# A change to a kernel

A Trainium2 kernel in Tile. Each change is traced through the code before it is run; then its result is given, and at the end why.

## The inputs

From the reference program:

~~~python
D_MODEL = 2048
BATCH = 1
SEQ = 256
DEPTH = 1
D_RNN = 2048
RNN_BLOCKS = 16
RNN_BLOCK_W = D_RNN // RNN_BLOCKS
CONV_W = 4
LRU_C = 8.0
HEAD_DIM = 128
HEADS_PER_GROUP = 8
DILATED_GROUPS = ((128, 1), (512, 4), (2048, 16))
N_GROUPS = len(DILATED_GROUPS)
N_ATTN_HEADS = N_GROUPS * HEADS_PER_GROUP
D_QKV = N_ATTN_HEADS * HEAD_DIM
D_ATTN_OUT = HEADS_PER_GROUP * HEAD_DIM
ATTN_BLOCK = 128
ROPE_THETA = 500000.0
ROT_DIM = HEAD_DIM // 4
NORM_EPS = 1e-6
SPLIT_SIZES = (D_RNN, D_RNN, D_QKV, D_QKV, D_QKV, D_ATTN_OUT, D_MODEL, D_MODEL)
D_IN_TOTAL = 2 * D_RNN + 3 * D_QKV + D_ATTN_OUT + 2 * D_MODEL
kernel_name = "hybrid_rglru_dilated_attn_block"
_drawn_inputs = setup_inputs
def setup_inputs(seed: int = 0) -> dict:
    key = jax.random.key(seed)
    ks = jax.random.split(key, 16)
    f32 = jnp.float32
    nrm = lambda k, shape, scale: jax.random.normal(k, shape, f32) * scale
    u = jax.random.uniform(ks[8], (DEPTH, D_RNN), f32, 0.9, 0.999)
    s = u ** (1.0 / LRU_C)
    lru_lambda = jnp.log(s) - jnp.log1p(-s)
    return {
        "x": jax.random.normal(ks[0], (BATCH, SEQ, D_MODEL), f32),
        "ln_pre_g": 1.0 + nrm(ks[1], (DEPTH, D_MODEL), 0.02),
        "w_in": nrm(ks[2], (DEPTH, D_MODEL, D_IN_TOTAL), D_MODEL ** -0.5),
        "conv_w": nrm(ks[3], (DEPTH, CONV_W, D_RNN), CONV_W ** -0.5),
        "conv_b": nrm(ks[4], (DEPTH, D_RNN), 0.02),
        "w_rg": nrm(ks[5], (DEPTH, RNN_BLOCKS, RNN_BLOCK_W, RNN_BLOCK_W), RNN_BLOCK_W ** -0.5),
        "b_rg": nrm(ks[6], (DEPTH, D_RNN), 0.02),
        "w_ig": nrm(ks[7], (DEPTH, RNN_BLOCKS, RNN_BLOCK_W, RNN_BLOCK_W), RNN_BLOCK_W ** -0.5),
        "b_ig": nrm(ks[9], (DEPTH, D_RNN), 0.02),
        "lru_lambda": lru_lambda,
        "w_rnn_out": nrm(ks[10], (DEPTH, D_RNN, D_MODEL), D_RNN ** -0.5),
        "w_attn_out": nrm(ks[11], (DEPTH, D_ATTN_OUT, D_MODEL), D_ATTN_OUT ** -0.5),
        "w_o": nrm(ks[12], (DEPTH, D_MODEL, D_MODEL), D_MODEL ** -0.5),
        "ln_post_g": 1.0 + nrm(ks[13], (DEPTH, D_MODEL), 0.02),
    }
def setup_inputs(seed=0):
    import zlib
    import numpy as np
    out = dict(_drawn_inputs(seed))
    spreads = {}
    factors = {'b_rg': 8.0, 'b_ig': 8.0, 'ln_post_g': 3.925}
    for name, (base, spread) in spreads.items():
        noise = np.random.default_rng([zlib.crc32(name.encode()), seed]).standard_normal(out[name].shape)
        drawn = base * np.exp(spread * noise) if base else spread * noise
        out[name] = __import__('jax').numpy.asarray(drawn.astype(out[name].dtype))
    for name, factor in factors.items():
        out[name] = (out[name] * factor).astype(out[name].dtype)
    return out
~~~

## The kernel

This version passes the check below. Lines that stand in the diff are not repeated here, as marked.

~~~python
import math
from contextlib import ExitStack
import concourse.bass as bass
import concourse.tile as tile
from concourse import mybir
from concourse._compat import with_exitstack
F32 = mybir.dt.float32
F32R = mybir.dt.float32r
AF = mybir.ActivationFunctionType
ALU = mybir.AluOpType
AX = mybir.AxisListType
P = 128
D = 2048
S = 256
NK = D // P
GRP = 512
HD = 128
NH = 8
NG = 3
ROT = 32
EPS = 1e-6
SCALE = HD ** -0.5
OFF_RX = 0
OFF_RG = 2048
OFF_Q = 4096
OFF_K = OFF_Q + 3072
OFF_V = OFF_K + 3072
OFF_AG = OFF_V + 3072
OFF_GR = OFF_AG + 1024
OFF_GA = OFF_GR + 2048
CW, CB, BR, BI, LAM, GP = 0, 4, 5, 6, 7, 8
NPAR = 9
# ... lines 33 to 39 stand in the diff
                                          mybir.EngineType.Pool}))
    const = ctx.enter_context(tc.tile_pool(name="const", bufs=1))
    big = ctx.enter_context(tc.tile_pool(name="big", bufs=1))
    raw = ctx.enter_context(tc.tile_pool(name="raw", bufs=3))
    spl = ctx.enter_context(tc.tile_pool(name="spl", bufs=4))
# ... lines 45 to 73 stand in the diff
    def tick():
        now[0] += 1
        heavy = True
        for job in list(jobs):
            if job[0] <= now[0] and (heavy or job[2]):
                heavy = heavy and job[2]
                step(job)
    def step(job):
        try:
            d = next(job[1])
            job[2] = isinstance(d, float)
            job[0] = now[0] + int(d)
        except StopIteration:
            jobs.remove(job)
    def spawn(gen):
        job = [now[0], gen, False]
        jobs.append(job)
        step(job)
    def finish_jobs():
        while jobs:
            tick()
    ones = const.tile([P, P], F32, name="ones")
    nc.gpsimd.memset(ones, 1.0)
    first = const.tile([P, 1], F32, name="first")
    nc.scalar.activation(first, ones[:, 0:1], AF.Copy)
    warm = ps_aux.tile([P, GRP], F32, name="warm", tag="aux")
    for _ in range(WARM):
# ... lines 101 to 107 stand in the diff
            nc.sync.dma_start(par_sb, par)
# ... lines 109 to 129 stand in the diff
            c0 = g * 1024 + half * GRP
            plan += [(w_in, OFF_Q + c0, NK, f"q{g}{half}"), (w_in, OFF_K + c0, NK, f"k{g}{half}")]
        plan += [(w_in, OFF_V + g * 1024 + half * GRP, NK, f"v{g}{half}") for g in range(NG)]
        plan.append((w_in, OFF_AG + half * GRP, NK, f"ag{half}"))
    plan += [(w_in, OFF_GA + j * GRP, NK, f"ga{j}") for j in range(4)]
    for j in range(4):
        plan += [(w_in, OFF_RX + j * GRP, NK, f"rx{j}"), (w_in, OFF_RG + j * GRP, NK, f"rg{j}")]
        if j < 2:
            plan += [(w_attn_out, jj * GRP, 8, f"ao{jj}") for jj in (2 * j, 2 * j + 1)]
        elif j == 2:
            plan.append((w_in, OFF_GR, NK, "gr0"))
    plan += [(w_in, OFF_GR + j * GRP, NK, f"gr{j}") for j in range(1, 4)]
    plan += [(w_rnn_out, j * GRP, NK, f"ro{j}") for j in range(4)]
    plan += [(w_o, j * GRP, range(3), f"o{j}") for j in range(2)] + [(w_o, j * GRP, [3], f"o{j}") for j in range(2)]
    plan += [(w_o, j * GRP, NK, f"o{j}") for j in range(2, 4)]
    def raw_stream():
        first = True
        for w, col0, nk, tag in plan:
            for kq in range(nk // 4) if isinstance(nk, int) else nk:
                t = raw.tile([P, 4, GRP], F32, name=f"raw_{tag}_{kq}", tag="raw")
                n = 4 if not first else 1 if kq == 0 else 2
                xs = load_x(kq, n) if first else iter(())
                for k0 in range(0, 4, n):
                    if n > 1:
                        next(xs, None)
                    r0 = (kq * 4 + k0) * P
                    nc.sync.dma_start(t[:, k0:k0 + n, :], w[r0:r0 + n * P, col0:col0 + GRP]
                                      .rearrange("(k p) n -> p k n", p=P))
                    if n == 1:
                        next(xs)
                yield tag, kq * 4, n, t, xs
            first = False
    def weight_stream():
        raws, queue = raw_stream(), []
        while True:
            while len(queue) < 3:
                r = next(raws, None)
                if r is None:
                    break
                queue.append(r)
            if not queue:
                return
            tag, kk0, n, t, xs = queue[0]
            for k in range(0, 4, 2):
                h = spl.tile([P, 2, GRP], F32R, name=f"wh_{tag}_{kk0 + k}", tag="wh")
                l = spl.tile([P, 2, GRP], F32R, name=f"wl_{tag}_{kk0 + k}", tag="wl")
                m = min(n, 2)
                for i in range(0, 2, m):
                    if m == 2:
                        next(xs, None)
                    src = t[:, k + i:k + i + m, :]
                    nc.scalar.activation(h[:, i:i + m, :], src, AF.Copy)
                    nc.vector.tensor_tensor(l[:, i:i + m, :], src, h[:, i:i + m, :].bitcast(F32), op=ALU.subtract)
                    if m == 1:
                        next(xs)
                if k == 2:
                    queue.pop(0)
                    for r in raws:
                        queue.append(r)
                        break
                yield tag, kk0 + k, [(h[:, kk, :], l[:, kk, :]) for kk in range(2)]
    stream = weight_stream()
    ready = []
    def next_pair(tag):
        while len(ready) <= AHEAD:
            p = next(stream, None)
            if p is None:
                break
            ready.append(p)
        p = ready.pop(0)
        assert p[0] == tag
        return p[1], p[2]
    def mm_tok(acc, t, k, lh, ll, wh, wl, nk):
        ts = slice(t * P, (t + 1) * P)
        acc = acc[t] if isinstance(acc, list) else acc[:, t, :]
# ... lines 205 to 211 stand in the diff
            k0, pair = next_pair(tag)
# ... lines 213 to 256 stand in the diff
        lam = par_sb[:, LAM, :]
        e, z, z2, acc = (sp[:, i, :] for i in range(4))
        yield 3
        nc.vector.tensor_scalar(z, lam, -1.0, None, op0=ALU.mult)
        nc.vector.tensor_tensor(z, z, lam, op=ALU.max)
        nc.scalar.activation(e, z, AF.Exp, scale=-1.0)
        yield 1
        nc.vector.tensor_scalar(z, e, 2.0, None, op0=ALU.add)
        nc.vector.reciprocal(z, z)
        nc.vector.tensor_tensor(z, z, e, op=ALU.mult)
        nc.vector.tensor_tensor(z2, z, z, op=ALU.mult)
        nc.vector.tensor_scalar(acc, z2, 1.0 / 19, 1.0 / 17, op0=ALU.mult, op1=ALU.add)
        for n in (15, 13, 11, 9, 7, 5, 3, 1):
            nc.vector.tensor_tensor(acc, acc, z2, op=ALU.mult)
            nc.vector.tensor_scalar(acc, acc, 1.0 / n, None, op0=ALU.add)
            if n % 4 == 3:
                yield 2
        nc.vector.tensor_tensor(acc, acc, z, op=ALU.mult)
# ... lines 275 to 284 stand in the diff
        for i, w in enumerate((w_rg, w_ig)):
            nc.sync.dma_start(gw[:, i * 512:(i + 1) * 512].rearrange("p (n d) -> p n d", d=P),
# ... lines 287 to 303 stand in the diff
        yield 1
        xch, xcl = split(xc, f"xc{j}")
        yield 2
        rt, it = bigt(f"rt{j}"), bigt(f"it{j}")
        for c in range(4):
            if c:
                yield 1
            n = j * 4 + c
            cs = slice(c * S, (c + 1) * S)
            pg = ps_aux.tile([P, 2, S], F32, name=f"pg{n}", tag="aux")
            for i in range(2):
                ws = slice((i * 4 + c) * P, (i * 4 + c + 1) * P)
                nc.tensor.matmul(pg[:, i, :], gwh[:, ws], xch[:, cs], start=(i == 0), stop=False, skip_group_check=True)
                nc.tensor.matmul(pg[:, i, :], gwh[:, ws], xcl[:, cs], start=False, stop=False, skip_group_check=True)
# ... lines 318 to 324 stand in the diff
            if c == 2:
                yield 2
            n = j * 4 + c
# ... lines 328 to 334 stand in the diff
        nc.scalar.activation(th, th, AF.Sqrt, scale=-1.0)
        yield 2
        nc.vector.tensor_tensor(it, it, th, op=ALU.mult)
        yield 1
        h = bigt(f"h{j}")
        hsv[j] = h
        for c in range(4):
            cs = slice(c * S, (c + 1) * S)
# ... lines 343 to 363 stand in the diff
    qkv = {}
# ... lines 365 to 371 stand in the diff
            r = work.tile([P, 4, 4, 32], F32, name=f"{kind}r{g}{half}{t}", tag="rope")
            nc.scalar.activation(r.rearrange("p e h j -> p h e j"), acc[:, t, :].rearrange("p (h e j) -> p h e j", h=4, e=4),
                                 AF.Copy, scale=rstd[:, t:t + 1])
            m = work.tile([P, 2, 4, ROT], F32, name=f"{kind}m{g}{half}{t}", tag="ropem")
            rot = r[:, 0]
            cosb = trig_sb[:, t, 0, :].unsqueeze(1).to_broadcast([P, 4, ROT])
            nc.vector.tensor_tensor(m[:, 0], rot, cosb, op=ALU.mult)
            for o in range(2):
                sn = trig_sb[:, t, 1, o * hf:(o + 1) * hf].unsqueeze(1).to_broadcast([P, 4, hf])
# ... lines 381 to 394 stand in the diff
    def v_group(g, half, acc):
        v = bigt(f"v{g}{half}")
        v4 = v.rearrange("p (t h d) -> p t h d", t=2, d=HD)
        for t in range(2):
            nc.scalar.activation(v4[:, t].rearrange("p h d -> p (h d)"), acc[:, t, :], AF.Copy,
                                 scale=rstd[:, t:t + 1])
        qkv["v", g, half] = v4
    sgate = {}
    def attn_gate(half, acc):
        z = bigt(f"agz{half}")
        sg = bigt(f"ags{half}")
        z3, s3 = (a.rearrange("p (t n) -> p t n", n=GRP) for a in (z, sg))
        for t in range(2):
            nc.scalar.activation(z3[:, t], acc[:, t, :], AF.Copy, scale=rstd[:, t:t + 1])
            nc.scalar.activation(s3[:, t], acc[:, t, :], AF.Sigmoid, scale=rstd[:, t:t + 1])
        nc.vector.tensor_tensor(z, z, sg, op=ALU.mult)
        sgate[half] = z3
    prob, rden = {}, {}
    def scores(half, hh):
        h = half * 4 + hh
        while ("k", 2, half) not in qkv or ("q", 2, half) not in qkv:
            yield 1
        rden[h] = const.tile([P, 2, 4], F32, name=f"rd{h}")
        (qh, ql), (kh, kl) = qkv["q", 0, half], qkv["k", 0, half]
        exs = []
        for t in range(2):
            if t:
                yield 1
            ts = slice(t * P, (t + 1) * P)
            st = rden[h][:, t]
            ss = ps_aux.tile([P, GRP], F32, name=f"ss{h}{t}", tag="aux")
            nc.tensor.matmul(ss[:, :S], qh[:, hh, ts], kh[:, hh, :], start=True, stop=False)
            nc.tensor.matmul(ss[:, :S], qh[:, hh, ts], kl[:, hh, :], start=False, stop=False)
            nc.tensor.matmul(ss[:, :S], ql[:, hh, ts], kh[:, hh, :], start=False, stop=True)
            for g in (1, 2):
                nc.tensor.matmul(ss[:, (g + 1) * P:(g + 2) * P], qkv["q", g, half][:, hh, ts],
                                 qkv["k", g, half][:, t, :, hh, :], start=True, stop=True)
            sm = work.tile([P, GRP], F32, name=f"sm{h}{t}", tag="sm")
            nc.vector.tensor_tensor_reduce(out=sm, in0=ss, in1=mask_sb[:, t], scale=1.0, scalar=-3e38, op0=ALU.add,
                                           op1=ALU.max, accum_out=st[:, 0:1])
            nc.vector.tensor_scalar(st[:, 1:2], st[:, 0:1], -SCALE, None, op0=ALU.mult)
            ex = work.tile([P, GRP], F32, name=f"ex{h}{t}", tag="ex")
            nc.scalar.activation(ex.rearrange("p (e c j) -> p c e j", e=4, c=4),
                                 sm.rearrange("p (c e j) -> p c e j", c=4, e=4),
                                 AF.Exp, bias=st[:, 1:2], scale=SCALE, accum_out=st[:, 2:3])
            exs.append(ex)
# ... lines 441 to 452 stand in the diff
        h = half * 4 + hh
        if hh == 0:
            og[half] = [work.tile([P, 4, 4, 32], F32, name=f"og{half}{t}", tag="og") for t in range(2)]
        oo = ps_aux.tile([P, GRP], F32, name=f"oo{h}", tag="aux")
        for t in range(2):
            ts = slice(t * P, (t + 1) * P)
            for c, (g, kt) in enumerate(((0, 0), (0, 1), (1, t), (2, t))):
                nc.tensor.matmul(oo[:, ts], prob[h][:, t, c, :], qkv["v", g, half][:, kt, hh, :],
                                 start=(c == 0 and t == 0), stop=(c == 3), skip_group_check=True)
        for t in range(2):
            ts = slice(t * P, (t + 1) * P)
            nc.vector.scalar_tensor_tensor(og[half][t][:, :, hh, :], oo[:, ts].rearrange("p (e j) -> p e j", e=4),
                                           rden[h][:, t, 3:4],
                                           sgate[half][:, t, hh * HD:(hh + 1) * HD].rearrange("p (e j) -> p e j", e=4),
                                           op0=ALU.mult, op1=ALU.mult)
# ... lines 468 to 476 stand in the diff
        yield n
        yield from gen
    for half in range(2):
        for g in range(NG):
            if half == 0 and g == 0:
                spawn(norm_stats("q", proj_tok(xh, xl, NK, "q00")))
                nc.sync.dma_start(trig_sb, trig)
                nc.sync.dma_start(mask_sb, masks)
                spawn(qk_group("k", g, half, proj_tok(xh, xl, NK, "k00")))
            else:
                spawn(qk_group("q", g, half, proj_tok(xh, xl, NK, f"q{g}{half}")))
# ... lines 488 to 507 stand in the diff
        for t in range(2):
            nc.vector.tensor_tensor(ya[j][:, t], acc[:, t, :], ya[j][:, t], op=ALU.mult)
# ... lines 510 to 517 stand in the diff
        elif j == 2:
            gr.append(gate(0, "gr"))
    for j in range(1, 4):
        gr.append(gate(j, "gr"))
# ... lines 522 to 528 stand in the diff
            nc.vector.tensor_tensor(m3[:, t], acc[:, t, :], m3[:, t], op=ALU.mult)
# ... lines 530 to 537 stand in the diff
            mh[j * 4 + c], ml[j * 4 + c] = (a[:, c * S:(c + 1) * S] for a in (h, l))
    gp = [bigt(f"gp{i}") for i in range(2)]
    xres = [[bigt(f"xres{t}{i}") for i in range(2)] for t in range(2)]
    def load_last():
        for i in range(2):
            nc.sync.dma_start(gp[i], g_post[i * 1024:(i + 1) * 1024].partition_broadcast(P))
# ... lines 544 to 550 stand in the diff
    spawn(after(2, load_last()))
    y = [[bigt(f"y{t}{i}") for i in range(2)] for t in range(2)]
    fin = const.tile([P, 2, 8], F32, name="fin")
    def square(j, t, acc):
        s2 = work.tile([P, GRP], F32, name=f"sq{j}{t}", tag="sm")
        nc.scalar.activation(s2, acc, AF.Square, accum_out=fin[:, t, j:j + 1])
    def gain(j, t, acc):
        cs = slice((j % 2) * GRP, (j % 2 + 1) * GRP)
        nc.vector.tensor_tensor(y[t][j // 2][:, cs], acc, gp[j // 2][:, cs], op=ALU.mult)
    def last(t, acc):
        f = fin[:, t]
        square(3, t, acc)
        nc.scalar.activation(f[:, 5:6], f[:, 3:4], AF.Sqrt, bias=f[:, 4:5], scale=1.0 / D)
        nc.vector.reciprocal(f[:, 6:7], f[:, 5:6])
        hw = GRP // 2
        for j, c0, c1 in ((1, 0, hw), (1, hw, GRP), (0, 0, GRP), (2, 0, GRP), (3, 0, GRP)):
            if j == 3:
                gain(3, t, acc)
            cs = slice((j % 2) * GRP + c0, (j % 2) * GRP + c1)
            yj, xj = y[t][j // 2][:, cs], xres[t][j // 2][:, cs]
            if j == 0:
                nc.scalar.activation(yj, yj, AF.Copy, scale=f[:, 6:7])
                nc.gpsimd.tensor_tensor(yj, yj, xj, op=ALU.add)
            else:
                nc.vector.scalar_tensor_tensor(yj, yj, f[:, 6:7], xj, op0=ALU.mult, op1=ALU.add)
        for j, c0, c1 in ((1, 0, hw), (1, hw, GRP), (2, 0, GRP), (0, 0, GRP), (3, 0, GRP)):
            cs = slice((j % 2) * GRP + c0, (j % 2) * GRP + c1)
            nc.sync.dma_start(out[t * P:(t + 1) * P, j * GRP + c0:j * GRP + c1], y[t][j // 2][:, cs])
    accs = [proj_tok(mh, ml, NK, f"o{j}", steps=6) for j in range(2)]
    for j in range(3):
        acc = proj_tok(mh, ml, NK, f"o{j}", *((accs[j], 2) if j < 2 else ()))
        for t in range(2):
            square(j, t, acc[:, t, :])
            gain(j, t, acc[:, t, :])
    finish_jobs()
    for t in range(2):
        nc.vector.tensor_reduce(fin[:, t, 4:5], fin[:, t, 0:3], axis=AX.X, op=ALU.add)
        nc.vector.tensor_scalar(fin[:, t, 4:5], fin[:, t, 4:5], 1.0 / D, EPS, op0=ALU.mult, op1=ALU.add)
    acc = [ps_aux.tile([P, GRP], F32, name=f"acc_o3{t}", tag="aux") for t in range(2)]
    held = []
    for i in range(NK // 2):
        k0, pair = next_pair("o3")
        if i < NK // 4:
            for kk, (wh, wl) in enumerate(pair):
                for t in range(2):
                    mm_tok(acc, t, k0 + kk, mh, ml, wh, wl, NK)
        else:
            held.append((k0, pair))
    for t in range(2):
        for k0, pair in held:
# ... lines 601 to 611 stand in the diff
        own = tok[t * P:(t + 1) * P][None, :]
        d0 = q - tok[None, :]
        d1 = q - own
        masks[t, :, :S][(d0 >= 0) & (d0 <= 128)] = 0.0
        masks[t, :, S:S + P][(d1 >= 0) & (d1 % 4 == 0) & (d1 <= 512)] = 0.0
        masks[t, :, S + P:][(d1 >= 0) & (d1 % 16 == 0) & (d1 <= 2048)] = 0.0
    half = ROT // 2
    inv = np.exp(np.float32(-math.log(500000.0)) * np.arange(half, dtype=np.float32) * np.float32(2.0 / ROT))
    ang = tok.astype(np.float32)[:, None] * inv[None, :].astype(np.float32)
    cos, sin = np.cos(ang), np.sin(ang)
    trig = np.stack([np.concatenate([cos, cos], 1), np.concatenate([-sin, sin], 1)], 1).astype(np.float32)
    trig = trig.reshape(2, P, 2, ROT).transpose(1, 0, 2, 3)
    return np.ascontiguousarray(masks.transpose(1, 0, 2)), np.ascontiguousarray(trig)
def kernel(x, ln_pre_g, w_in, conv_w, conv_b, w_rg, b_rg, w_ig, b_ig, lru_lambda,
           w_rnn_out, w_attn_out, w_o, ln_post_g):
    import numpy as np
# ... lines 628 to 640 stand in the diff
    nc = bacc.Bacc("TRN2", target_bir_lowering=False, num_devices=1)
    arrays, args = {}, []
    for name in _INS:
        a = np.ascontiguousarray(given[name])
        arrays[f"in_{name}_dram"] = a
        args.append(nc.dram_tensor(f"in_{name}_dram", a.shape, mybir.dt.from_np(a.dtype), kind="ExternalInput").ap())
    args.append(nc.dram_tensor("out_0_dram", (S, D), F32, kind="ExternalOutput").ap())
    with tile.TileContext(nc, schedule_with_timeline_sim=True) as tc:
# ... lines 649 to 652 stand in the diff
~~~

## The check

Each version is built for the chip and then run in the instruction-level simulator with its race detector on. The run must end, and the outputs must be finite and agree with the reference within bounds. A version can fail by a data race, a semaphore race, a deadlock, NaN or inf, wrong values, a read of memory that it has not written, or a refusal by the build. The simulator fills memory that was never written with NaN and refuses most reads of bytes that still belong to an earlier tile. Tile gives a tile its slot at its first write; tiles of one tag take their slots in the order in which the code first writes them, while other ready work may be reordered; a deadlock over slots is found when the kernel is built.

## Change 1, to the kernel above

~~~diff
--- before.py
+++ after.py
@@ -33,7 +33,7 @@
 WARM = 11
 AHEAD = 3
 @with_exitstack
-def hybrid_block(ctx: ExitStack, tc: tile.TileContext, x, xt, par, g_post, w_in, w_rg, w_ig,
+def hybrid_block(ctx: ExitStack, tc: tile.TileContext, xc_rows, xct, xn_rows, xnt, par, g_post, w_in, w_rg, w_ig,
                  w_rnn_out, w_attn_out, w_o, masks, trig, out):
     nc = tc.nc
     ctx.enter_context(tc.manual_schedule(engines={mybir.EngineType.SP, mybir.EngineType.PE, mybir.EngineType.Activation, mybir.EngineType.DVE,
@@ -45,29 +45,40 @@
     work = ctx.enter_context(tc.tile_pool(name="work", bufs=2))
     ps_acc = ctx.enter_context(tc.tile_pool(name="ps_acc", bufs=2, space=bass.MemoryType.PSUM))
     ps_aux = ctx.enter_context(tc.tile_pool(name="ps_aux", bufs=4, space=bass.MemoryType.PSUM))
-    NBIG = 28
+    NBIG = 29
     def bigt(name, dt=F32):
         return big.tile([P, 1024], dt, name=name, tag="big", bufs=NBIG)
-    def split(src, name, eng=None):
+    def split(src, name):
         h, l = bigt(f"{name}h", F32R), bigt(f"{name}l", F32R)
         nc.scalar.activation(h, src, AF.Copy)
-        (eng or nc.vector).tensor_tensor(l, src, h.bitcast(F32), op=ALU.subtract)
+        nc.vector.tensor_tensor(l, src, h.bitcast(F32), op=ALU.subtract)
         return h, l
-    def turn(dst, srcs, name):
-        tr = work.tile([P, 2, 4, P], F32, name=f"tr{name}", tag="turn")
-        for t in range(2):
-            nc.vector.transpose(tr[:, t].rearrange("p e n -> p (e n)"), srcs[t])
-        d4 = dst.rearrange("p (t b n) -> p t b n", t=2, b=4)
-        for b in range(4):
-            yield 1.0
-            for e in range(4):
-                nc.sync.dma_start(d4[e * 32:(e + 1) * 32, :, b, :], tr[b * 32:(b + 1) * 32, :, e, :])
+    class Turn:
+        def __init__(self, dst, name):
+            self.dst = dst
+            self.tr = work.tile([P, 2, 4, P], F32, name=f"tr{name}", tag="turn")
+        def take(self, t, src):
+            nc.vector.transpose(self.tr[:, t].rearrange("p e n -> p (e n)"), src)
+        def ship(self):
+            d4 = self.dst.rearrange("p (t b n i) -> p t b (n i)", t=2, b=4, n=4)
+            for b in range(4):
+                yield 1.0
+                for e in range(4):
+                    nc.sync.dma_start(d4[e * 32:(e + 1) * 32, :, b, :], self.tr[b * 32:(b + 1) * 32, :, e, :])
     def split_turned(t, name):
         h, l = bigt(f"{name}h", F32R), bigt(f"{name}l", F32R)
         src, h4, l4 = (a.rearrange(f"p ({o}) -> p u c i", u=8, c=4, i=32)
                        for a, o in ((t, "u c i"), (h, "c u i"), (l, "c u i")))
         nc.scalar.activation(h4, src, AF.Copy)
         nc.vector.tensor_tensor(l4, src, h4.bitcast(F32), op=ALU.subtract)
+        return h, l
+    def split_in_time(t, name):
+        h, l = bigt(f"{name}h", F32R), bigt(f"{name}l", F32R)
+        s5 = t.rearrange("p (r w c i) -> p w c r i", r=4, w=2, c=4, i=32)
+        h5, l5 = (a.rearrange("p (c w i r) -> p w c r i", r=4, w=2, c=4, i=32) for a in (h, l))
+        for w in range(2):
+            nc.scalar.activation(h5[:, w], s5[:, w], AF.Copy)
+            nc.vector.tensor_tensor(l5[:, w], s5[:, w], h5[:, w].bitcast(F32), op=ALU.subtract)
         return h, l
     jobs = []
     now = [0]
@@ -101,7 +112,11 @@
         nc.tensor.matmul(warm[:, 0:P], ones, ones, start=True, stop=True)
     par_sb = const.tile([P, NPAR, NK], F32, name="par_sb")
     xh, xl = [], []
-    sq = [bigt("sq0"), bigt("sq1")]
+    def split_x(t, h, l, q, k):
+        s = slice(k * S, (k + 1) * S)
+        gk = par_sb[:, GP, q * 4 + k:q * 4 + k + 1]
+        nc.scalar.activation(h[:, s], t[:, s], AF.Copy, scale=gk)
+        nc.vector.scalar_tensor_tensor(l[:, s], t[:, s], gk, h[:, s].bitcast(F32), op0=ALU.mult, op1=ALU.subtract)
     def load_x(q, n):
         t, h, l = bigt(f"xr{q}"), bigt(f"xh{q}", F32R), bigt(f"xl{q}", F32R)
         if q == 0:
@@ -109,21 +124,36 @@
         for k0 in range(0, 4, n):
             r0 = q * 512 + k0 * P
             nc.sync.dma_start(t[:, k0 * S:(k0 + n) * S].rearrange("p (k n) -> p k n", n=S),
-                              xt[r0:r0 + n * P, :].rearrange("(k p) n -> p k n", p=P))
+                              xct[r0:r0 + n * P, :].rearrange("(k p) n -> p k n", p=P))
             yield
         for k in range(4):
             s = slice(k * S, (k + 1) * S)
-            gk = par_sb[:, GP, q * 4 + k:q * 4 + k + 1]
-            nc.scalar.activation(h[:, s], t[:, s], AF.Copy, scale=gk)
-            nc.vector.scalar_tensor_tensor(l[:, s], t[:, s], gk, h[:, s].bitcast(F32), op0=ALU.mult, op1=ALU.subtract)
+            split_x(t, h, l, q, k)
             xh.append(h[:, s])
             xl.append(l[:, s])
-            if k == 3:
-                nc.gpsimd.tensor_tensor(sq[min(q, 1)], t, t, op=ALU.mult)
-                if q:
-                    nc.gpsimd.tensor_tensor(sq[0], sq[0], sq[1], op=ALU.add)
             if (k + 1) % n == 0 or n == 4:
                 yield
+    nh, nl = [], []
+    def load_in_time():
+        ts = [bigt(f"xnr{q}") for q in range(2)]
+        def fetch(q):
+            nc.sync.dma_start(ts[q].rearrange("p (k n) -> p k n", n=S),
+                              xnt[q * 512:(q + 1) * 512, :].rearrange("(k p) n -> p k n", p=P))
+        fetch(0)
+        yield
+        fetch(1)
+        yield
+        for q in range(4):
+            h, l = bigt(f"nh{q}", F32R), bigt(f"nl{q}", F32R)
+            if q >= 2:
+                ts.append(bigt(f"xnr{q}"))
+                fetch(q)
+            for k in range(4):
+                split_x(ts[q], h, l, q, k)
+                nh.append(h[:, k * S:(k + 1) * S])
+                nl.append(l[:, k * S:(k + 1) * S])
+                if k % 2:
+                    yield
     plan = []
     for half in range(2):
         for g in range(NG):
@@ -205,7 +235,7 @@
         nc.tensor.matmul(acc, lh[k][:, ts], wh, start=(k == 0), stop=False)
         nc.tensor.matmul(acc, lh[k][:, ts], wl, start=False, stop=False)
         nc.tensor.matmul(acc, ll[k][:, ts], wh, start=False, stop=(k == nk - 1))
-    def proj_tok(lh, ll, nk, tag, acc=None, steps=None):
+    def proj_tok(lh, ll, nk, tag, acc=None, steps=None, along=iter(())):
         if acc is None:
             acc = ps_acc.tile([P, 2, GRP], F32, name=f"acc_{tag}", tag="acc")
         for _ in range(steps or nk // 2):
@@ -213,44 +243,30 @@
             for kk, (wh, wl) in enumerate(pair):
                 for t in range(2):
                     mm_tok(acc, t, k0 + kk, lh, ll, wh, wl, nk)
-            tick()
-        return acc
-    def proj_chan(tag):
-        acc = ps_acc.tile([P, 4, S], F32, name=f"acc_{tag}", tag="acc")
-        for _ in range(NK // 2):
-            k0, pair = next_pair(tag)
-            for kk, (wh, wl) in enumerate(pair):
-                k = k0 + kk
-                for c in range(4):
-                    cs = slice(c * P, (c + 1) * P)
-                    nc.tensor.matmul(acc[:, c, :], wh[:, cs], xh[k], start=(k == 0 and c % 2 == 0),
-                                     stop=False, skip_group_check=True)
-                    nc.tensor.matmul(acc[:, c, :], wh[:, cs], xl[k], start=False, stop=False,
-                                     skip_group_check=True)
-                    nc.tensor.matmul(acc[:, c, :], wl[:, cs], xh[k], start=False, stop=(k == NK - 1),
-                                     skip_group_check=True)
+            next(along, None)
             tick()
         return acc
     mask_sb = const.tile([P, 2, GRP], F32, name="mask_sb")
     trig_sb = const.tile([P, 2, 2, ROT], F32, name="trig_sb")
     rstd = const.tile([P, 2], F32, name="rstd")
-    rstd_bc = const.tile([P, S], F32, name="rstd_bc")
+    rstd_t = const.tile([P, 2], F32, name="rstd_t")
+    def row_stats(dst, rows, name):
+        ss = const.tile([P, 2, 2], F32, name=f"ss{name}")
+        xs = [[bigt(f"xs{name}{t}{i}") for i in range(2)] for t in range(2)]
+        for t in range(2):
+            for i in range(2):
+                nc.sync.dma_start(xs[t][i], rows[t * P:(t + 1) * P, i * 1024:(i + 1) * 1024])
+        yield 2
+        for t in range(2):
+            for i in range(2):
+                nc.scalar.activation(xs[t][i], xs[t][i], AF.Square, accum_out=ss[:, t, i:i + 1])
+                yield 1
+        nc.vector.tensor_reduce(dst, ss, axis=AX.X, op=ALU.add)
+        nc.vector.tensor_scalar(dst, dst, 1.0 / D, EPS, op0=ALU.mult, op1=ALU.add)
+        nc.scalar.activation(dst, dst, AF.Sqrt)
+        nc.vector.reciprocal(dst, dst)
     def norm_stats(kind, acc):
-        s = sq[0]
-        nc.gpsimd.tensor_tensor(s[:, 0:512], s[:, 0:512], s[:, 512:1024], op=ALU.add)
-        nc.gpsimd.tensor_tensor(s[:, 0:256], s[:, 0:256], s[:, 256:512], op=ALU.add)
-        yield 5
-        pb = ps_aux.tile([P, 512], F32, name="pb", tag="aux")
-        nc.tensor.matmul(pb[:, 0:S], ones, s[:, 0:S], start=True, stop=True)
-        for t in range(2):
-            nc.tensor.matmul(pb[:, S + t:S + t + 1], s[:, t * P:(t + 1) * P], ones[:, 0:1], start=False, stop=True,
-                             skip_group_check=True)
-        for dst, src in ((rstd_bc, pb[:, 0:S]), (rstd, pb[:, S:S + 2])):
-            nc.vector.tensor_scalar(dst, src, 1.0 / D, EPS, op0=ALU.mult, op1=ALU.add)
-        for dst in (rstd_bc, rstd):
-            nc.scalar.activation(dst, dst, AF.Sqrt)
-            nc.vector.reciprocal(dst, dst)
-        yield 1
+        yield from row_stats(rstd, xc_rows, "c")
         yield from qk_group(kind, 0, 0, acc)
     sp = const.tile([P, 4, NK], F32, name="sp")
     def softplus():
@@ -275,10 +291,6 @@
         nc.vector.tensor_scalar(e, lam, -1.0, 0.0, op0=ALU.mult, op1=ALU.max)
         nc.vector.scalar_tensor_tensor(e, acc, 2.0, e, op0=ALU.mult, op1=ALU.add)
         nc.vector.tensor_scalar(e, e, -8.0, None, op0=ALU.mult)
-    def natural(ap):
-        return ap.rearrange("p (l q r) -> p r q l", l=16, q=4, r=4)
-    def classes(ap):
-        return ap.rearrange("p (r q l) -> p r q l", l=16, q=4, r=4)
     hsv = {}
     def load_gates(j):
         gw = bigt(f"gw{j}")
@@ -287,17 +299,27 @@
                               w[j * 4:j * 4 + 4].rearrange("n c d -> c n d"))
         return gw
     def rnn_front(j, acc, gw, nsp):
+        ut = bigt(f"ut{j}")
+        turned = Turn(ut, f"u{j}")
+        for t in range(2):
+            if t:
+                yield 1.0
+            r = work.tile([P, 4, 4, 32], F32, name=f"ur{j}{t}", tag="rope")
+            nc.scalar.activation(r.rearrange("p e n j -> p n e j"), acc[:, t, :].rearrange("p (n e j) -> p n e j", n=4, e=4),
+                                 AF.Copy, scale=rstd_t[:, t:t + 1])
+            turned.take(t, r.rearrange("p e n j -> p (e n j)"))
+        yield from turned.ship()
         u, xc = bigt(f"u{j}"), bigt(f"xc{j}")
-        for c in range(4):
-            cs = slice(c * S, (c + 1) * S)
-            nc.vector.tensor_tensor(natural(u[:, cs]), classes(acc[:, c, :]), classes(rstd_bc), op=ALU.mult)
-        gwh, gwl = split(gw, f"gw{j}", nc.gpsimd)
+        yield 1
+        gwh, gwl = split(gw, f"gw{j}")
+        yield 3
+        nc.scalar.activation(u.rearrange("p (n v i) -> p v n i", n=4, v=8), ut.rearrange("p (v n i) -> p v n i", v=8, n=4), AF.Copy)
         for c in range(4):
             yield 1
             n, c0 = j * 4 + c, c * S
             def pp(i):
                 return par_sb[:, i, n:n + 1]
-            nc.gpsimd.tensor_scalar(xc[:, c0:c0 + S], u[:, c0:c0 + S], pp(CW + 3), pp(CB), op0=ALU.mult, op1=ALU.add)
+            nc.scalar.activation(xc[:, c0:c0 + S], u[:, c0:c0 + S], AF.Identity, scale=pp(CW + 3), bias=pp(CB))
             for back in (1, 2, 3):
                 nc.vector.scalar_tensor_tensor(xc[:, c0 + back:c0 + S], u[:, c0:c0 + S - back], pp(CW + 3 - back),
                                                xc[:, c0 + back:c0 + S], op0=ALU.mult, op1=ALU.add)
@@ -318,7 +340,7 @@
                 nc.tensor.matmul(pg[:, i, :], gwl[:, ws], xch[:, cs], start=False, stop=True, skip_group_check=True)
             nc.scalar.activation(rt[:, cs], pg[:, 0, :], AF.Sigmoid, bias=par_sb[:, BR, n:n + 1])
             nc.scalar.activation(it[:, cs], pg[:, 1, :], AF.Sigmoid, bias=par_sb[:, BI, n:n + 1])
-        nc.gpsimd.tensor_tensor(it, it, xc, op=ALU.mult)
+        nc.vector.tensor_tensor(it, it, xc, op=ALU.mult)
         yield 1
         a, th = bigt(f"a{j}"), bigt(f"th{j}")
         for c in range(4):
@@ -328,7 +350,7 @@
             cs = slice(c * S, (c + 1) * S)
             nc.scalar.activation(a[:, cs], rt[:, cs], AF.Exp, scale=nsp[:, n:n + 1])
             nc.scalar.activation(th[:, cs], rt[:, cs], AF.Tanh, scale=nsp[:, n:n + 1])
-        nc.gpsimd.tensor_tensor(rt, a, a, op=ALU.mult)
+        nc.scalar.activation(rt, a, AF.Square)
         yield 2
         nc.vector.scalar_tensor_tensor(th, rt, 1.0, th, op0=ALU.add, op1=ALU.mult)
         yield 1
@@ -343,21 +365,29 @@
             nc.vector.tensor_tensor_scan(h[:, cs], a[:, cs], it[:, cs], 0.0, ALU.mult, ALU.add)
     rnn_h, rnn_l = {}, {}
     def rnn_back(j, acc):
-        z = bigt(f"z{j}")
-        z4 = z.rearrange("p (c n) -> p c n", n=S)
-        nc.vector.tensor_tensor(z4, acc, rstd_bc.unsqueeze(1).to_broadcast([P, 4, S]), op=ALU.mult)
-        sg = bigt(f"sg{j}")
-        nc.scalar.activation(sg, z, AF.Sigmoid)
-        nc.gpsimd.tensor_tensor(z, z, sg, op=ALU.mult)
-        yield 2
+        zt = bigt(f"zt{j}")
+        turned = Turn(zt, f"z{j}")
+        for t in range(2):
+            if t:
+                yield 1.0
+            z = work.tile([P, 4, 4, 32], F32, name=f"zr{j}{t}", tag="rope")
+            sg = work.tile([P, 4, 4, 32], F32, name=f"sg{j}{t}", tag="ex")
+            src = acc[:, t, :].rearrange("p (n e j) -> p n e j", n=4, e=4)
+            for o, f in ((z, AF.Copy), (sg, AF.Sigmoid)):
+                nc.scalar.activation(o.rearrange("p e n j -> p n e j"), src, f, scale=rstd_t[:, t:t + 1])
+            z, sg = (o.rearrange("p e n j -> p (e n j)") for o in (z, sg))
+            nc.vector.tensor_tensor(z, z, sg, op=ALU.mult)
+            turned.take(t, z)
+        yield from turned.ship()
+        yield 3
         while j not in hsv:
             yield 1
         yield 1
-        for c in range(4):
-            cs = slice(c * S, (c + 1) * S)
-            nc.vector.tensor_tensor(classes(z[:, cs]), classes(z[:, cs]), natural(hsv[j][:, cs]), op=ALU.mult)
-        yield 1
-        h, l = split(z, f"rn{j}", nc.gpsimd)
+        z = bigt(f"z{j}")
+        z4, h4 = (o.rearrange("p (n v i) -> p n v i", n=4, v=8) for o in (z, hsv[j]))
+        nc.vector.tensor_tensor(z4, zt.rearrange("p (v n i) -> p n v i", v=8, n=4), h4, op=ALU.mult)
+        yield 1
+        h, l = split(z, f"rn{j}")
         for c in range(4):
             rnn_h[j * 4 + c] = h[:, c * S:(c + 1) * S]
             rnn_l[j * 4 + c] = l[:, c * S:(c + 1) * S]
@@ -365,7 +395,7 @@
     def qk_group(kind, g, half, acc):
         tr = bigt(f"{kind}T{g}{half}")
         hf = ROT // 2
-        rs = []
+        turned = Turn(tr, f"{kind}{g}{half}")
         for t in range(2):
             if t:
                 yield 1
@@ -381,14 +411,14 @@
                 nc.vector.tensor_tensor(m[:, 1, :, o * hf:(o + 1) * hf], rot[:, :, (1 - o) * hf:(2 - o) * hf], sn,
                                         op=ALU.mult)
             nc.vector.tensor_tensor(rot, m[:, 0], m[:, 1], op=ALU.add)
-            rs.append(r.rearrange("p e h j -> p (e h j)"))
-        yield from turn(tr, rs, f"{kind}{g}{half}")
+            turned.take(t, r.rearrange("p e h j -> p (e h j)"))
+        yield from turned.ship()
         yield 5
         if g == 0:
             qkv[kind, g, half] = tuple(a.rearrange("p (c n) -> p c n", c=4) for a in split_turned(tr, f"{kind}s{half}"))
         elif kind == "q":
             q = bigt(f"qc{g}{half}")
-            nc.gpsimd.tensor_copy(q.rearrange("p (h u i) -> p u h i", h=4, u=8), tr.rearrange("p (u h i) -> p u h i", u=8, h=4))
+            nc.scalar.activation(q.rearrange("p (h u i) -> p u h i", h=4, u=8), tr.rearrange("p (u h i) -> p u h i", u=8, h=4), AF.Copy)
             qkv[kind, g, half] = q.rearrange("p (h n) -> p h n", h=4)
         else:
             qkv[kind, g, half] = tr.rearrange("p (t b h i) -> p t b h i", t=2, b=4, h=4)
@@ -441,12 +471,15 @@
         yield 1
         nc.vector.reciprocal(rden[h][:, :, 3:4], rden[h][:, :, 2:3])
         pt = bigt(f"pt{h}")
-        yield from turn(pt, exs, f"p{h}")
+        turned = Turn(pt, f"p{h}")
+        for t in range(2):
+            turned.take(t, exs[t])
+        yield from turned.ship()
         yield 3
         prob[h] = bigt(f"pr{h}").rearrange("p (t c n) -> p t c n", t=2, c=4)
         for t in range(2):
-            nc.gpsimd.tensor_copy(prob[h][:, t].rearrange("p c (b i) -> p b c i", b=4),
-                                  pt[:, t * GRP:(t + 1) * GRP].rearrange("p (b c i) -> p b c i", b=4, c=4))
+            nc.scalar.activation(prob[h][:, t].rearrange("p c (b i) -> p b c i", b=4),
+                                 pt[:, t * GRP:(t + 1) * GRP].rearrange("p (b c i) -> p b c i", b=4, c=4), AF.Copy)
     aoh, aol = {}, {}
     og = {}
     def weighted(half, hh):
@@ -468,9 +501,12 @@
         if hh == 3:
             yield 1
             ot = bigt(f"ot{half}")
-            yield from turn(ot, [o.rearrange("p e h j -> p (e h j)") for o in og[half]], f"o{half}")
+            turned = Turn(ot, f"o{half}")
+            for t in range(2):
+                turned.take(t, og[half][t].rearrange("p e h j -> p (e h j)"))
+            yield from turned.ship()
             yield 3
-            h, l = split_turned(ot, f"at{half}")
+            h, l = split_in_time(ot, f"at{half}")
             for c in range(4):
                 aoh[half * 4 + c], aol[half * 4 + c] = (a[:, c * S:(c + 1) * S] for a in (h, l))
     def after(n, gen):
@@ -488,20 +524,23 @@
                 spawn(qk_group("k", g, half, proj_tok(xh, xl, NK, f"k{g}{half}")))
         for hh in range(4):
             spawn(after(3, scores(half, hh)))
+        if half:
+            spawn(row_stats(rstd_t, xn_rows, "t"))
         for g in range(NG):
             v_group(g, half, proj_tok(xh, xl, NK, f"v{g}{half}"))
-        attn_gate(half, proj_tok(xh, xl, NK, f"ag{half}"))
+        x2 = load_in_time() if half else iter(())
+        attn_gate(half, proj_tok(xh, xl, NK, f"ag{half}", along=x2))
         for hh in range(4):
             spawn(after(2, weighted(half, hh)))
-    def gate(j, nm):
-        acc = proj_tok(xh, xl, NK, f"{nm}{j}")
+    def gate(j, nm, along=iter(())):
+        acc = proj_tok(nh, nl, NK, f"{nm}{j}", along=along)
         s = bigt(f"{nm}{j}").rearrange("p (t n) -> p t n", n=GRP)
         for t in range(2):
-            nc.scalar.activation(s[:, t], acc[:, t, :], AF.Sigmoid, scale=rstd[:, t:t + 1])
+            nc.scalar.activation(s[:, t], acc[:, t, :], AF.Sigmoid, scale=rstd_t[:, t:t + 1])
         return s
     nsp = sp[:, 0, :]
     spawn(after(2, softplus()))
-    ya = [gate(j, "ga") for j in range(4)]
+    ya = [gate(j, "ga", x2) for j in range(4)]
     finish_jobs()
     def y_attn(j):
         acc = proj_tok(aoh, aol, 8, f"ao{j}")
@@ -510,8 +549,8 @@
     gr = []
     for j in range(4):
         gw = load_gates(j)
-        spawn(rnn_front(j, proj_chan(f"rx{j}"), gw, nsp))
-        spawn(rnn_back(j, proj_chan(f"rg{j}")))
+        spawn(rnn_front(j, proj_tok(nh, nl, NK, f"rx{j}"), gw, nsp))
+        spawn(rnn_back(j, proj_tok(nh, nl, NK, f"rg{j}")))
         if j < 2:
             y_attn(2 * j)
             y_attn(2 * j + 1)
@@ -522,7 +561,8 @@
     finish_jobs()
     mh, ml = {}, {}
     def merge(j, acc):
-        m3, mt, ms = gr[j], bigt(f"mt{j}"), []
+        m3, mt = gr[j], bigt(f"mt{j}")
+        turned = Turn(mt, f"m{j}")
         for t in range(2):
             if t:
                 yield 1
@@ -530,8 +570,8 @@
             m = work.tile([P, GRP], F32, name=f"m{j}{t}", tag="ex")
             nc.vector.tensor_tensor(m.rearrange("p (e c j) -> p c e j", e=4, c=4), *(
                 a[:, t].rearrange("p (c e j) -> p c e j", c=4, e=4) for a in (m3, ya[j])), op=ALU.add)
-            ms.append(m)
-        yield from turn(mt, ms, f"m{j}")
+            turned.take(t, m)
+        yield from turned.ship()
         yield 3
         h, l = split_turned(mt, f"m{j}")
         for c in range(4):
@@ -544,7 +584,7 @@
             yield 5
         for t in range(2):
             for i in range(2):
-                nc.sync.dma_start(xres[t][i], x[t * P:(t + 1) * P, i * 1024:(i + 1) * 1024])
+                nc.sync.dma_start(xres[t][i], xn_rows[t * P:(t + 1) * P, i * 1024:(i + 1) * 1024])
                 yield 4
     for j in range(4):
         spawn(merge(j, proj_tok(rnn_h, rnn_l, NK, f"ro{j}")))
@@ -601,11 +641,11 @@
             for kk, (wh, wl) in enumerate(pair):
                 mm_tok(acc, t, k0 + kk, mh, ml, wh, wl, NK)
         last(t, acc[t])
-_INS = ["x", "xt", "par", "g_post", "w_in", "w_rg", "w_ig", "w_rnn_out", "w_attn_out", "w_o", "masks", "trig"]
+_INS = ["xc_rows", "xct", "xn_rows", "xnt", "par", "g_post", "w_in", "w_rg", "w_ig", "w_rnn_out", "w_attn_out", "w_o", "masks", "trig"]
 def _constants():
     import numpy as np
     n = np.arange(S)
-    tok = (n // 64) + 4 * ((n % 64) // 16) + 16 * (n % 16)
+    tok = (n // 64) + 4 * (n % 64)
     masks = np.full((2, P, GRP), -1e30, np.float32)
     for t in range(2):
         q = tok[t * P:(t + 1) * P][:, None]
@@ -628,13 +668,14 @@
     import concourse.bacc as bacc
     from concourse.bass_utils import run_bass_kernel_spmd as run
     x = np.asarray(x)
-    xp = np.ascontiguousarray(x[0].reshape(16, 4, 4, D).transpose(2, 1, 0, 3).reshape(S, D))
+    xn = x[0]
+    xp = np.ascontiguousarray(xn.reshape(64, 4, D).transpose(1, 0, 2).reshape(S, D))
     rows = [np.asarray(conv_w)[0], np.asarray(conv_b), np.asarray(b_rg), np.asarray(b_ig),
             np.asarray(lru_lambda), np.asarray(ln_pre_g)]
     par = np.concatenate(rows, 0).reshape(NPAR, NK, P).transpose(2, 0, 1)
     masks, trig = _constants()
     given = {
-        "x": xp, "xt": xp.T, "par": par, "g_post": np.asarray(ln_post_g)[0], "w_in": np.asarray(w_in)[0],
+        "xc_rows": xp, "xct": xp.T, "xn_rows": xn, "xnt": xn.T, "par": par, "g_post": np.asarray(ln_post_g)[0], "w_in": np.asarray(w_in)[0],
         "w_rg": np.asarray(w_rg)[0], "w_ig": np.asarray(w_ig)[0], "w_rnn_out": np.asarray(w_rnn_out)[0],
         "w_attn_out": np.asarray(w_attn_out)[0], "w_o": np.asarray(w_o)[0], "masks": masks, "trig": trig,
     }
@@ -649,4 +690,4 @@
         hybrid_block(tc, *args)
     r = run(nc, [arrays], core_ids=[0])
     got = r.results[0]["out_0_dram"]
-    return np.ascontiguousarray(got.reshape(4, 4, 16, D).transpose(2, 1, 0, 3)).reshape(1, S, D)
+    return got.reshape(1, S, D)
~~~

### Trace

1. Hunks in order.
 - Signature: four x tensors replace two. `NBIG` 28 to 29; `split` loses `eng`; `turn` becomes class `Turn` (tag "turn"); new `split_in_time`.
 - `sq` tiles go; `split_x` factored out; `load_in_time` fills `nh`/`nl` (tag "big").
 - `proj_tok` gains `along`; `proj_chan` goes; `rstd_bc` becomes `rstd_t` [P,2]; `row_stats` replaces the Pool squares and the "pb" bank.
 - `rnn_front`/`rnn_back`: token-major PSUM, then `Turn`; Pool ops move to ACT or DVE.
 - `qk_group`, `scores`, `weighted`, `merge`: use `Turn`. Gates use `nh`, `nl`, `rstd_t`.
 - Host: `tok`, `xp`, `given`, output reshape.

2. Space, since a 4 KiB tile is added. big 29*4096=118784; raw 3*8192=24576; spl 2 tags*4*4096=32768. Work, two each: turn 4096, rope 2048, ropem 1024, sm 2048, ex 2048, og 2048, sum 26624. const: 512+32+576+4096+512, three stats at 32 bytes each plus `rstd_t` 32, sp 256, rd 8*32, fin 64, in all 6432. The total is 209184 against about 208 KiB. It fits by about 3,600 bytes. PSUM: 2*2 banks + 4*1 = 8.

3. Token order. `reshape(64, 4, D).transpose(1, 0, 2)` puts token 4l+r in row 64r+l; `tok = (n // 64) + 4 * (n % 64)` is the same. Tile t holds classes 2t and 2t+1, so keys at distances divisible by 4 or 16 lie in the same tile, as `(1, t), (2, t)` require. Masks and rope are built from `tok`.

4. `Turn`. Transposed 32-blocks give tr[b*32+j, t, e, n*32+i] = src[b*32+i, e, n, j]. The DMA to `d4[e * 32:(e + 1) * 32, :, b, :]` gives dst[e*32+j, (t b) n i]. Shapes are [32,2,128] on both sides, the same as the old view. In `rnn_front` r is [e,n,j] for column n*128+e*32+j, so ut is "(v n i)"; the ACT copy to "(n v i)" gives u[channel block][time]. The conv shifts within S columns in true time, and the scan matches.

5. `split_in_time`: source u = r*2+w, so l = w*32+i and natural time is 4l+r = w*128+4i+r. The target "(c w i r)" has exactly that offset. Each w slice has three free dims, as `split_turned` already has. `aoh` is then natural, like `nh`, `rstd_t`, `xn_rows` and the returned rows. One mixed order would give wrong values; none appears: `ya`, `gr`, `rn` and `xres` are all natural.

6. Are `nh` entries appended before use? `x2` needs ten nexts. ag1 makes eight: fetch 0, fetch 1, then six half-quarters, giving 12 entries. ga0 reads 0,1 in its first step and then `next(along, None)` adds 12,13; step two adds 14,15. Step 7 needs 12,13, which are present. `ts[q]` for q=2 is appended just before its fetch.

7. Is `rstd_t` written before ga0 reads it? One heavy job runs per tick, and row_stats is spawned last. With the k21 spawn as tick 0: q21 takes heavy tick 2; `scores` 0 polls on 3..9; k21 finishes on 10. Score 0 runs 11,12,13; score 1 14,15,16; score 2 17,18,19; prob 0 on 20; score 3 21,22; prob 1 on 23; score 3 take on 24. Row_stats squares on 25, 27, 28, 29 (prob 2 has 26) and writes `rstd_t` on 30. ga0's sigmoid comes after tick 40. For "c", the squares take ticks 2..5 and q00 is read on ticks 6 and 7 of k00's eight, before q10 needs that PSUM slot.

8. Big slots in the attention phase. Around tick 22: xh/xl 8, at0 2, qk 8, xs 4, v 2, one pr, two pt = 27. At ag1 step 7: 8+2+3 v + 3 pr + 1 pt + 6 nh/nl + xnr2 = 24. Both are under 29.

9. Big slots in the RNN phase, the tightest place. With front j spawned at F: gw split +6, u +9, conv +10..13, xc split +14, gates +16..19, a/th +20, h +28; back j takes three more heavy ticks. Back 0 holds the heavy ticks to F0+31, so front 1 slips by 2. Likewise front 2 slips by 4 and front 3 by 6.
 Front 3's gates thus fall on F3+22..25. gr2's first write follows tick F3+24. Live then: nh/nl 8, ya 4, rn0..2 6, gr0 and gr1 2, gwh, gwl, xc, xch, xcl, rt, it 7, zt3 1 = 28, and gr2 makes 29.

10. Does 29 deadlock? `NBIG = 29` gives exactly that many, and tick F3+25 first-writes no new tile. At F3+26, five are dead before `a` and `th`. gr3 comes after +32. Earlier j peaks are lower: j=0 16+9=25, j=2 about 26. In the merge phase rn 8, gr/ya/mh/ml together 8, gp/xres 6 and mt 1 make 23.

11. Tag "turn", two slots, now held from the first take. Scores: 13-17, 16-20, 19-23, 24-28, never three. o0 spans 38-42 while q01 starts at 40: two. Front +0..5 and back +8..13 are disjoint. rope and ex tiles die in the step that takes them.

12. PSUM `acc`: front and back read t=0 at spawn and t=1 after `yield 1.0`, which runs even when the heavy slot is gone, so the slot two projections later is free. Each acc[:, t, :] is one 2 KiB bank with its own start at k=0, so groups do not share written-bits.

13. Operands. The removed Pool ops become ACT or DVE ops on SBUF. `AF.Identity` takes [P,1] scale and bias, and the Trainium skill's ScalarE page allows per-partition pointers for both. The Square with `accum_out` fills all four columns of `ss` before the reduce. The `_INS` order matches the signature. A few allocation-free lines inside `rnn_front` are left out; no claim rests on them.

14. Weighing: no order mismatch, unwritten read or unmatched slot was found. The riskiest point is gr2's first write with 28 others live, closed by `NBIG = 29`; next is `rstd_t` at tick 30, closed by ga0's read after tick 40. The forecast is that the check is passed, with leftover risk in the slot count.

Verdict before the run: it passes the check (chance of passing: 85 in 100).

### Result

The version passed the check. It also gave the right result on a Trainium2 chip.

## Why change 1 passed

A near version deadlocked:

~~~text
DeadlockException: Deadlock detected!
Tile acc_q10_492 (needed by I-499, InstMatmult from kernel.py::232) is waiting for a slot of tag 'acc' of pool 'ps_acc' (bufs=2); all of that tag's slots are held by acc_k00_329, acc_q00_100.
Tile qr001_511 (needed by I-512, InstActivation from kernel.py::398) is waiting for a slot of tag 'rope' of pool 'work' (bufs=2); all of that tag's slots are held by kr000_485, qr000_477.
If the tiles on a line above must be live at the same time, raise bufs= for their tag or give some of them another tag.
  line 677, in kernel: with tile.TileContext(nc, schedule_with_timeline_sim=True) as tc:
~~~

From that version to this one (the hunks that bear on the fault; 8 others are left out):

~~~diff
--- before.py
+++ after.py
@@ -54,13 +54,16 @@
         nc.vector.tensor_tensor(l, src, h.bitcast(F32), op=ALU.subtract)
         return h, l
-    def turn(dst, srcs, name):
-        tr = work.tile([P, 2, 4, P], F32, name=f"tr{name}", tag="turn")
-        for t in range(2):
-            nc.vector.transpose(tr[:, t].rearrange("p e n -> p (e n)"), srcs[t])
-        d4 = dst.rearrange("p (t b n) -> p t b n", t=2, b=4)
-        for b in range(4):
-            yield 1.0
-            for e in range(4):
-                nc.sync.dma_start(d4[e * 32:(e + 1) * 32, :, b, :], tr[b * 32:(b + 1) * 32, :, e, :])
+    class Turn:
+        def __init__(self, dst, name):
+            self.dst = dst
+            self.tr = work.tile([P, 2, 4, P], F32, name=f"tr{name}", tag="turn")
+        def take(self, t, src):
+            nc.vector.transpose(self.tr[:, t].rearrange("p e n -> p (e n)"), src)
+        def ship(self):
+            d4 = self.dst.rearrange("p (t b n i) -> p t b (n i)", t=2, b=4, n=4)
+            for b in range(4):
+                yield 1.0
+                for e in range(4):
+                    nc.sync.dma_start(d4[e * 32:(e + 1) * 32, :, b, :], self.tr[b * 32:(b + 1) * 32, :, e, :])
     def split_turned(t, name):
         h, l = bigt(f"{name}h", F32R), bigt(f"{name}l", F32R)
@@ -250,11 +253,12 @@
     def row_stats(dst, rows, name):
         ss = const.tile([P, 2, 2], F32, name=f"ss{name}")
-        xs = [bigt(f"xs{name}{i}") for i in range(2)]
+        xs = [[bigt(f"xs{name}{t}{i}") for i in range(2)] for t in range(2)]
         for t in range(2):
             for i in range(2):
-                nc.sync.dma_start(xs[i], rows[t * P:(t + 1) * P, i * 1024:(i + 1) * 1024])
-            yield 2
+                nc.sync.dma_start(xs[t][i], rows[t * P:(t + 1) * P, i * 1024:(i + 1) * 1024])
+        yield 2
+        for t in range(2):
             for i in range(2):
-                nc.scalar.activation(xs[i], xs[i], AF.Square, accum_out=ss[:, t, i:i + 1])
+                nc.scalar.activation(xs[t][i], xs[t][i], AF.Square, accum_out=ss[:, t, i:i + 1])
                 yield 1
         nc.vector.tensor_reduce(dst, ss, axis=AX.X, op=ALU.add)
@@ -372,7 +378,6 @@
             z, sg = (o.rearrange("p e n j -> p (e n j)") for o in (z, sg))
             nc.vector.tensor_tensor(z, z, sg, op=ALU.mult)
-            zs.append(z)
-        zt = bigt(f"zt{j}")
-        yield from turn(zt, zs, f"z{j}")
+            turned.take(t, z)
+        yield from turned.ship()
         yield 3
         while j not in hsv:
@@ -391,5 +396,5 @@
         tr = bigt(f"{kind}T{g}{half}")
         hf = ROT // 2
-        rs = []
+        turned = Turn(tr, f"{kind}{g}{half}")
         for t in range(2):
             if t:
~~~

The delicate place is the start of attention, where the q00 and k00 rotations share two `rope` slots and two `acc` slots. The deciding rule, from the build message, is that a tile waits while every slot of its tag is held.

In the near version `row_stats` yielded 2 inside `for t in range(2)`. Its squares fell on ticks 2, 3, 6 and 7 after the spawn, and `qr000` on tick 8. The k00 job was then spawned and wrote `kr000`, and `qr001` was due only on tick 9. `qr000` could not be released, because `turn` transposed both halves only after `qr001`. The message names exactly these: `qr001` waits on `kr000` and `qr000`, and `acc_q10` waits on `acc_k00` and `acc_q00`, whose second half `qr001`'s activation still has to read.

Two lines now prevent this. With all four DMAs before one `yield 2`, the squares run on ticks 2 to 5, and q00 is read on ticks 6 and 7, before k00's job is spawned. `turned.take(t, ...)` transposes each half at once, so a rope tile is freed before the job writes its next one. Which of the two would suffice alone is not run.

The kernel before the change also collected `rs`. Its `yield 5` and `yield 1` put q00 on ticks 6 and 7, which protected it.

The trace in hindsight. The forecast was right. Steps 7 and 11 decided it: q00 is read on ticks 6 and 7 of k00's eight, and rope tiles "die in the step that takes them". Step 13 is false in "A few allocation-free lines inside `rnn_front` are left out": the main listing and the diff hunks together print the whole function. The recount otherwise agrees: 209184 bytes, leaving about 3,600; ten `next` calls for `load_in_time`; `rstd_t` on tick 30; 28 live tiles plus `gr2`. The pass settles the doubt over `big` slots and over the mixed token orders. Step 14 ranked `gr2` as the riskiest place, while the near version's message is about rope and acc.

To carry over. When a change delays one of several interleaved jobs by a few yields, recount which job writes the shared tags between its two halves, and check that each half's tile is consumed before the next half needs a slot, unless a slot of its tag is then still free.
